# A change to a kernel

A Trainium2 kernel in Tile. Each change is traced through the code before it is run; then its result is given, and at the end why.

## The inputs

From the reference program:

~~~python
D_MODEL = 1024
BATCH = 1
SEQ = 256
DEPTH = 1
N_MIXERS = 3
GRID_W = 64
DEEPNORM_ALPHA = (2 * DEPTH) ** 0.25
DEEPNORM_BETA = (8 * DEPTH) ** -0.25
LN_EPS = 1e-5
GLA_HEADS = 4
GLA_KEY_DIM = D_MODEL // 2
GLA_VAL_DIM = D_MODEL
GLA_HEAD_K = GLA_KEY_DIM // GLA_HEADS
GLA_HEAD_V = GLA_VAL_DIM // GLA_HEADS
GLA_GATE_RANK = 16
GLA_TAU = 16.0
GLA_CHUNK = 64
GLA_NORM_EPS = 1e-6
GLA_IN_WIDTH = 2 * GLA_KEY_DIM + 2 * GLA_VAL_DIM + 2 * GLA_GATE_RANK
HYENA_ORDER = 2
HYENA_POS_EMB = 33
HYENA_FILTER_HIDDEN = 64
HYENA_DECAY_TARGET = 1e-2
HYENA_FAST_DECAY = 0.3
HYENA_SLOW_DECAY = 1.5
HYENA_WINDOW_SHIFT = 0.05
HYENA_FILTER_INIT = 0.05
NA_HEAD_DIM = 32
NA_HEADS = D_MODEL // NA_HEAD_DIM
NA_WIN_ROWS = 8
NA_WIN_COLS = 16
NA_QUERY_COLS = 16
NA_BAND_COLS = NA_WIN_COLS + NA_QUERY_COLS
N_EXPERTS = 32
TOP_K = 4
MOE_D_FF = D_MODEL
SWIGLU_ALPHA = 1.702
SWIGLU_LIMIT = 7.0
N_GLA_LAYERS = len(range(0, DEPTH, N_MIXERS))
N_NA_LAYERS = len(range(2, DEPTH, N_MIXERS))
~~~

The reference program's inputs, by name, type and shape:

~~~text
x: float32 [1, 256, 1024]
ln1_g: float32 [1, 1024]
ln1_b: float32 [1, 1024]
ln2_g: float32 [1, 1024]
ln2_b: float32 [1, 1024]
gla_w_in: float32 [1, 1024, 3104]
gla_gate_w2: float32 [1, 2, 16, 512]
gla_gate_b: float32 [1, 2, 512]
gla_norm_g: float32 [1, 256]
gla_w_out: float32 [1, 1024, 1024]
hy_w_in: float32 [0, 1024, 3072]
hy_b_in: float32 [0, 3072]
hy_conv_w: float32 [0, 3, 3072]
hy_conv_b: float32 [0, 3072]
hy_ffn_w1: float32 [0, 33, 64]
hy_ffn_b1: float32 [0, 64]
hy_sin_freq: float32 [0, 2, 64]
hy_ffn_w2: float32 [0, 64, 64]
hy_ffn_b2: float32 [0, 64]
hy_ffn_w3: float32 [0, 64, 4096]
hy_filt_bias: float32 [0, 2, 1024]
hy_w_out: float32 [0, 1024, 1024]
hy_b_out: float32 [0, 1024]
na_w_in: float32 [0, 1024, 3072]
na_b_in: float32 [0, 3072]
na_rpb: float32 [0, 32, 15, 31]
na_w_out: float32 [0, 1024, 1024]
na_b_out: float32 [0, 1024]
moe_router_w: float32 [1, 1024, 32]
moe_router_b: float32 [1, 32]
moe_w_gu: float32 [1, 32, 1024, 2048]
moe_b_gu: float32 [1, 32, 2048]
moe_w_down: float32 [1, 32, 1024, 1024]
moe_b_down: float32 [1, 32, 1024]
~~~

## The kernel

This version passes the check below.

~~~python
import concourse.bass as bass
import concourse.tile as tile
from concourse import mybir
from concourse._compat import with_exitstack
F32 = mybir.dt.float32
BF = mybir.dt.bfloat16
I32 = mybir.dt.int32
U32 = mybir.dt.uint32
U8 = mybir.dt.uint8
AF = mybir.ActivationFunctionType
OP = mybir.AluOpType
AX = mybir.AxisListType
L, D, P = 256, 1024, 128
H, DK, DV = 4, 128, 256
NE, TOPK, CAP = 32, 4, 64
WIN = 3104
ALPHA = 2.0 ** 0.25
NSLOT = 23
NCH = 12
@with_exitstack
def encoder_kernel(ctx, tc, x, ln1_g, ln1_b, ln2_g, ln2_b, w_in, gate_w2, gate_b, norm_g, w_out,
                   router_w, router_b, w_gu, b_gu, w_down, b_down, out):
    nc = tc.nc
    dve, act, pe, pool, sync = nc.vector, nc.scalar, nc.tensor, nc.gpsimd, nc.sync
    ring = ctx.enter_context(tc.tile_pool(name="ring", bufs=1))
    fixed = ctx.enter_context(tc.tile_pool(name="fixed", bufs=1))
    work = ctx.enter_context(tc.tile_pool(name="work", bufs=2))
    psum = ctx.enter_context(tc.tile_pool(name="psum", bufs=1, space=bass.MemoryType.PSUM))
    dpool = ctx.enter_context(tc.tile_pool(name="dpool", bufs=1, space=bass.MemoryType.DRAM))
    ctx.enter_context(tc.manual_schedule())
    def slot(i, name, shape=(P, 2048), dt=F32):
        return ring.tile(list(shape), dt, name=name, tag=f"s{i}")
    def keep(shape, name, dt=F32, tag=None):
        return fixed.tile(list(shape), dt, name=name, **({"tag": tag} if tag else {}))
    def bank(i, name, shape=(P, 512), dt=F32):
        return psum.tile(list(shape), dt, name=name, tag=f"b{i}")
    def dram(t, off, ap):
        return bass.AP(tensor=t.tensor, offset=t.offset + off, ap=ap)
    def mm(o, l, r, start, stop):
        pe.matmul(o, l, r, start=start, stop=stop, skip_group_check=True)
    def copy(i, o, a):
        if i:
            act.activation(o, a, AF.Copy)
        else:
            dve.tensor_copy(o, a)
    xs = slot(0, "xs", (P, 2, D))
    for t in range(2):
        for c in range(2):
            sync.dma_start(xs[:, t, c * 512:(c + 1) * 512], dram(x, t * P * D + c * 512, [[D, P], [1, 512]]))
    mis = slot(1, "mis")
    wgl = mis[:, 0:256].rearrange("p (k c) -> p k c", k=8)
    rw = mis[:, 256:512].rearrange("p (k c) -> p k c", k=8)
    ngb = mis[:, 768:1024]
    glow = mis[:33, 1024:1280]
    rbb = mis[:, 1536:1568]
    sum10 = mis[:, 1632:1696]
    lnT = mis[:, 1696:1712]
    lnr = mis[:16, 1712:1840]
    sync.dma_start(wgl, dram(w_in, 3072, [[WIN, P], [P * WIN, 8], [1, 32]]))
    wgf = keep((P, 256), "wgf")
    wg = wgf.rearrange("p (k c) -> p k c", k=8)
    gT = wgf[:NE, :]
    c10 = keep((P, 2 * NE), "c10")
    sg = keep((P, 3, D), "sg", tag="xp")
    w2p = sg[:33, 2, :].rearrange("p (d c) -> p d c", d=2)
    pool.memset(w2p, 0.0)
    pool.memset(glow[32:33], 1.0)
    for d in range(2):
        act.dma_start(w2p[d * 16:(d + 1) * 16, d, :], dram(gate_w2, d * 16 * 512, [[512, 16], [1, 512]]))
    act.dma_start(w2p[32:33], dram(gate_b, 0, [[1024, 1], [512, 2], [1, 512]]))
    def load_in(ss, col, name):
        ts = []
        for c in range(4):
            t = slot(ss[c], f"{name}{c}", (P, 2, 1024))
            sync.dma_start(t, dram(w_in, 2 * c * P * WIN + col, [[WIN, P], [P * WIN, 2], [1, 1024]]))
            ts.append(t)
        return ts
    wqk = load_in((2, 3, 4, 5), 0, "wqk")
    sync.dma_start(ngb, dram(norm_g, 0, [[0, P], [1, DV]]))
    sync.dma_start(rw, dram(router_w, 0, [[NE, P], [P * NE, 8], [1, NE]]))
    sync.dma_start(rbb, dram(router_b, 0, [[0, P], [1, NE]]))
    sync.dma_start(lnr[0:8], dram(ln1_g, 0, [[P, 8], [1, P]]))
    sync.dma_start(lnr[8:16], dram(ln1_b, 0, [[P, 8], [1, P]]))
    wv = load_in((6, 7, 8, 9), 1024, "wv")
    bg = slot(22, "bg", (96, 2 * D))
    bp = keep((96, 2 * D), "bp", BF)
    for r in range(3):
        sync.dma_start(bg[r * 32:(r + 1) * 32, :], dram(b_gu, 0, [[2 * D, NE], [1, 2 * D]]))
    ints = slot(19, "ints", (P, 10, P), I32)
    ji, jp, xor = (ints[:, i, :] for i in range(3))
    pool.iota(ji, pattern=[[1, P]], base=0, channel_multiplier=0)
    pool.iota(jp, pattern=[[0, P]], base=0, channel_multiplier=1)
    ident = keep((P, P), "ident")
    dve.tensor_tensor(ident, ji, jp, op=OP.is_equal)
    dve.tensor_tensor(xor, ji, jp, op=OP.bitwise_xor)
    alphai = work.tile([P, P], F32, name="alphai", tag="w")
    dve.tensor_scalar(alphai, ident, ALPHA, None, op0=OP.mult)
    tri = keep((P, P), "tri", BF)
    dve.tensor_tensor(tri, jp, ji, op=OP.is_lt)
    masks = keep((P, 7, P), "masks", U8, tag="wT")
    for i in range(7):
        mk = ints[:, 3 + i, :]
        dve.tensor_scalar(mk, xor, 1 << i, None, op0=OP.bitwise_and)
        pool.tensor_copy(masks[:, i, :], mk)
    ones = keep((P, P), "ones", BF)
    pool.memset(ones, 1.0)
    onesf = keep((P, P), "onesf")
    pool.memset(onesf, 1.0)
    iota32 = keep((P, NE), "iota32")
    pool.iota(iota32, pattern=[[1, NE]], base=0, channel_multiplier=0, allow_small_or_imprecise_dtypes=True)
    slots2 = keep((P, 2, CAP), "slots2")
    pool.iota(slots2, pattern=[[0, 2], [1, CAP]], base=1, channel_multiplier=0,
              allow_small_or_imprecise_dtypes=True)
    sel = keep((96, NE), "sel", BF)
    for r in range(3):
        dve.tensor_copy(sel[r * 32:(r + 1) * 32, :], ident[r * 32:(r + 1) * 32, r * 32:(r + 1) * 32])
    eps = keep((P, 2), "eps")
    pool.memset(eps[:, 0:1], 1e-6)
    pool.memset(eps[:, 1:2], 1e-5)
    dummy = keep((P, 1), "dummy")
    def preload(f):
        act.activation(dummy, eps[:, 0:1], f)
    xT = slot(10, "xT", (P, 8, L))
    n = 0
    for t in range(2):
        for kk in range(2):
            pb = bank(n % 4, "pxT")
            for k in range(4):
                pe.transpose(pb[:, k * P:(k + 1) * P], xs[:, t, (kk * 4 + k) * P:(kk * 4 + k + 1) * P], ident)
            copy(n % 2, xT[:, kk * 4:kk * 4 + 4, t * P:(t + 1) * P], pb.rearrange("p (k t) -> p k t", k=4))
            n += 1
    pg = bank(4, "pglow")
    for k in range(8):
        mm(pg[:32, :L], wgl[:, k, :], xT[:, k, :], k == 0, k == 7)
    dve.tensor_copy(glow[:32], pg[:32, :L])
    A = slot(11, "A", (P, 2, H, L))
    na = slot(12, "na", (P, 4, 512))
    av = A.rearrange("p d (a h) t -> p (d a) (h t)", a=2)
    def gate_logits():
        for i in range(4):
            d, hh = divmod(i, 2)
            pb = bank(i, "plog")
            for h in range(2):
                hd = hh * 2 + h
                mm(pb[:, h * L:(h + 1) * L], w2p[:, d, hd * DK:(hd + 1) * DK], glow, True, True)
            dve.tensor_scalar(av[:, i, :], pb, 0.0, None, op0=OP.min)
            dve.scalar_tensor_tensor(na[:, i, :], av[:, i, :], 2.0, pb, op0=OP.mult, op1=OP.subtract)
        for i in range(4):
            act.activation(na[:, i, :], na[:, i, :], AF.Exp)
        for i in range(4):
            act.activation(na[:, i, :], na[:, i, :], AF.Ln, bias=1.0)
            dve.tensor_sub(av[:, i, :], av[:, i, :], na[:, i, :])
        for i in range(4):
            act.activation(av[:, i, :], av[:, i, :], AF.Exp, scale=1.0 / 16.0)
    QT = slot(13, "QT", (P, 2, H, L))
    KT = slot(14, "KT", (P, 2, H, L))
    KQ = slot(15, "KQ", (P, 2, H, L))
    scale = DK ** -0.5
    gate_logits()
    for h in range(H):
        pb = bank(4 + h, "pqk")
        for j in range(2):
            for k in range(8):
                mm(pb[:, j * L:(j + 1) * L], wqk[k // 2][:, k % 2, j * 512 + h * DK:j * 512 + (h + 1) * DK],
                   xT[:, k, :], k == 0, k == 7)
        act.activation(KQ[:, 1, h, :], pb[:, :L], AF.Copy, scale=scale)
        act.activation(KQ[:, 0, h, :], pb[:, L:], AF.Copy)
        dve.tensor_copy(KT[:, 0, h, :], pb[:, L:])
        pool.tensor_copy(KT[:, 1, h, :], KQ[:, 0, h, :])
        for j, d in ((0, 1), (1, 0)):
            dve.tensor_mul(QT[:, j, h, :], KQ[:, 1, h, :], A[:, d, h, :])
    pool.tensor_copy(bp, bg)
    for r in (1, 2):
        q = slice(r * 32, (r + 1) * 32)
        for _ in range(r):
            pool.tensor_sub(bg[q], bg[q], bp[q])
            pool.tensor_copy(bp[q], bg[q])
    pt = bank(0, "plnT")
    pe.transpose(pt[:, :16], lnr, ident[:16, :16])
    dve.tensor_copy(lnT, pt[:, :16])
    wog = load_in((16, 17, 18, 19), 2048, "wog")
    vv = slot(20, "vv", (P, 2, D))
    jobs = [(wv, True, t, nn) for t in range(2) for nn in range(2)]
    jobs += [(wog, False, t, nn) for t in range(2) for nn in range(2)]
    proj = {"job": 0, "k": 0, "pb": None}
    def proj_step(count=None, until=None):
        while count is None or count > 0:
            if proj["job"] >= len(jobs) or (until is not None and proj["job"] >= until):
                return
            w, isv, t, nn = jobs[proj["job"]]
            k = proj["k"]
            if k == 0:
                proj["pb"] = bank(proj["job"] % 2, "pvo")
            pb = proj["pb"]
            mm(pb, xT[:, k, t * P:(t + 1) * P], w[k // 2][:, k % 2, nn * 512:(nn + 1) * 512], k == 0, k == 7)
            proj["k"] += 1
            if count is not None:
                count -= 1
            if k == 7:
                proj["k"] = 0
                proj["job"] += 1
                cs = slice(nn * 512, (nn + 1) * 512)
                if isv:
                    act.activation(vv[:, t, cs], pb, AF.Copy)
                else:
                    sgs = sg[:, t, cs]
                    act.activation(sgs, pb, AF.Sigmoid)
                    dve.tensor_mul(sgs, sgs, pb)
                    pool.tensor_mul(sgs.rearrange("p (h v) -> p h v", h=2),
                                    sgs.rearrange("p (h v) -> p h v", h=2),
                                    ngb[:, None, :].to_broadcast([P, 2, DV]))
    AT = keep((P, 2, H, 2, P), "AT", tag="sw")
    TT = [A, sg[:, 2, :].rearrange("p (d h m) -> p d h m", d=2, h=H)]
    tts = keep((P, D), "tts", tag="ya")
    off = 0
    for lev in range(2, 8):
        w = 2 * H * (L >> lev)
        TT.append(tts[:, off:off + w].rearrange("p (d h m) -> p d h m", d=2, h=H))
        off += w
    def qview(h, half, b):
        base = QT[:, 0, h, half * P:(half + 1) * P]
        ap = [list(base.ap[0]), [2 * b, P // (2 * b)], [H * L + b, 2]]
        if b > 1:
            ap.append([1, b])
        return bass.AP(tensor=base.tensor, offset=base.offset, ap=ap)
    scb = {}
    def score_level(lev):
        for hh in range(2):
            pb = bank(2 + (2 * (lev + 1) + hh) % 4, "psc")
            scb[lev, hh] = pb
            for h in range(2):
                hd = hh * 2 + h
                for half in range(2):
                    o = pb[:, (h * 2 + half) * P:(h * 2 + half + 1) * P]
                    kk = KQ[:, 0, hd, half * P:(half + 1) * P]
                    mm(o, kk, KQ[:, 1, hd, half * P:(half + 1) * P] if lev < 0 else qview(hd, half, 1 << lev),
                       True, True)
    def score_store(lev):
        for hh in range(2):
            dst = AT[:, 0, hh * 2:hh * 2 + 2].rearrange("p h a t -> p (h a) t")
            src = scb[lev, hh].rearrange("p (a t) -> p a t", a=4)
            if lev < 0:
                dve.tensor_copy(dst, src)
            else:
                dve.copy_predicated(dst, masks[:, lev:lev + 1, :].to_broadcast([P, 4, P]), src)
    def advance(lev):
        b = 1 << lev
        tv = TT[lev].rearrange("p d h (m s) -> p d (h m) s", s=2)
        g = H * L // (2 * b)
        def decay(T, j, s, d):
            v = T[:, j].rearrange("p h (m s r) -> p (h m) s r", s=2, r=b)[:, :, s, :]
            dve.tensor_mul(v, v, tv[:, d, :, 1 - s:2 - s].to_broadcast([P, g, b]))
        for j in range(2):
            decay(KT, j, j, j)
        if lev < 6:
            for j in range(2):
                kv, kc = (T.rearrange("p h (m s r) -> p (h m) s r", s=2, r=2 * b)[:, :, j, :]
                          for T in (KT[:, j], KQ[:, 0]))
                act.activation(kc, kv, AF.Copy)
        decay(QT, 1, 1, 0)
        decay(QT, 0, 0, 1)
        t2 = TT[lev + 1].rearrange("p d h m -> p d (h m)")
        dve.tensor_mul(t2, tv[:, :, :, 0], tv[:, :, :, 1])
        score_store(lev)
    dve.tensor_mul(wg, rw, lnT[:, 0:8][:, :, None].to_broadcast([P, 8, NE]))
    dve.tensor_reduce(sum10[:, :NE], wg.rearrange("p k e -> p e k"), axis=AX.X, op=OP.add)
    dve.tensor_mul(rw, rw, lnT[:, 8:16][:, :, None].to_broadcast([P, 8, NE]))
    dve.tensor_reduce(sum10[:, NE:], rw.rearrange("p k e -> p e k"), axis=AX.X, op=OP.add)
    score_level(-1)
    score_store(-1)
    for lev in range(7):
        score_level(lev)
        advance(lev)
        proj_step(5)
    pt = bank(6, "pc10")
    mm(pt[:, :64], onesf, sum10, True, True)
    dve.tensor_copy(c10, pt[:, :64])
    dve.tensor_add(c10[:, NE:], c10[:, NE:], rbb)
    wo = []
    for c in range(4):
        t = slot(2 + c, f"wo{c}", (P, 4, 512))
        sync.dma_start(t, dram(w_out, (c % 2) * 4 * P * D + (c // 2) * 512, [[D, P], [P * D, 4], [1, 512]]))
        wo.append(t)
    for jt in range(2):
        pb = bank(6 + jt, "poff")
        for h in range(H):
            js, is_ = slice(jt * P, (jt + 1) * P), slice((1 - jt) * P, (2 - jt) * P)
            mm(pb[:, h * P:(h + 1) * P], KT[:, jt, h, js], QT[:, 1 - jt, h, is_], True, True)
        copy(jt, AT[:, 1, :, jt, :], pb.rearrange("p (h t) -> p h t", h=H))
    proj_step(until=6)
    ss = work.tile([P, 2, H], F32, name="ss", bufs=1)
    rstd = work.tile([P, 2, H], F32, name="rstd", bufs=1)
    o2 = slot(13, "o2", (P, 2, D))
    o2T = slot(14, "o2T", (P, 8, L))
    po = {}
    def values(t):
        for hh in range(2):
            pb = po[t, hh] = bank(2 + t * 2 + hh, "po")
            for h in range(2):
                hd = hh * 2 + h
                for jt in range(2):
                    lhs = AT[:, 0, hd, t, :] if jt == t else AT[:, 1, hd, jt, :]
                    mm(pb[:, h * DV:(h + 1) * DV], lhs, vv[:, jt, hd * DV:(hd + 1) * DV], jt == 0, jt == 1)
            for h in range(2):
                hd = hh * 2 + h
                act.activation(o2[:, t, hd * DV:(hd + 1) * DV], pb[:, h * DV:(h + 1) * DV], AF.Square,
                               accum_out=ss[:, t, hd:hd + 1])
        act.activation(rstd[:, t], ss[:, t], AF.Sqrt, scale=1.0 / DV, bias=eps[:, 0:1])
        dve.reciprocal(rstd[:, t], rstd[:, t])
    def gated(t):
        for hd in range(H):
            cs = slice(hd * DV, (hd + 1) * DV)
            dve.scalar_tensor_tensor(o2[:, t, cs], po[t, hd // 2][:, (hd % 2) * DV:(hd % 2 + 1) * DV],
                                     rstd[:, t, hd:hd + 1], sg[:, t, cs], op0=OP.mult, op1=OP.mult)
    def turn_o(t):
        for kk in range(2):
            pb = bank(6 + kk, "poT")
            for k in range(4):
                kb = kk * 4 + k
                pe.transpose(pb[:, k * P:(k + 1) * P], o2[:, t, kb * P:(kb + 1) * P], ident)
            copy(kk, o2T[:, kk * 4:kk * 4 + 4, t * P:(t + 1) * P], pb.rearrange("p (k t) -> p k t", k=4))
    values(0)
    gated(0)
    proj_step(until=7)
    turn_o(0)
    values(1)
    proj_step(until=8)
    gated(1)
    preload(AF.Sqrt)
    zl = keep((P, 2, D), "zl", tag="sw")
    zT = zl[:, 0, :].rearrange("p (k t) -> p k t", k=8)
    ln1 = (zl[:, 1, :], keep((P, D), "ln1b", tag="ya"))
    act.dma_start(ln1[0], dram(ln1_g, 0, [[0, P], [1, D]]))
    act.dma_start(ln1[1], dram(ln1_b, 0, [[0, P], [1, D]]))
    ph = {}
    def out_proj(t, nn, k0=0, k1=8):
        if k0 == 0:
            ph[t, nn] = bank(((0, 1), (2, 3))[t][nn], "ph")
        for k in range(k0, k1):
            mm(ph[t, nn], o2T[:, k, t * P:(t + 1) * P], wo[2 * nn + k // 4][:, k % 4, :], k == 0, k == 7)
    x1 = xs
    xp = keep((P, 2, 3, D), "xp", BF, tag="xp")
    lnst = work.tile([P, 2, 2, 6], F32, name="lnst", bufs=1)
    mv = work.tile([P, 2, 2], F32, name="mv", bufs=1)
    rs = work.tile([P, 2], F32, name="rs", bufs=1)
    posp = keep((P, 2, NE), "posp")
    gate = keep((P, 2, NE), "gate")
    mask = keep((P, 2, NE), "mask", BF)
    eqs = keep((P, 2, TOPK, NE), "eqs", tag="wT")
    dfs = work.tile([P, 2, TOPK], F32, name="dfs", bufs=1)
    exs = work.tile([P, 2, TOPK], F32, name="exs", bufs=1)
    sm = work.tile([P, 2], F32, name="sm", bufs=1)
    pl = {}
    def residual(t, nn):
        cs = slice(nn * 512, (nn + 1) * 512)
        dve.scalar_tensor_tensor(xs[:, t, cs], xs[:, t, cs], ALPHA, ph[t, nn], op0=OP.mult, op1=OP.add)
        dve.bn_stats(lnst[:, t, nn, :], xs[:, t, cs])
    def turn_z(t, nn):
        pb = bank(6 + nn, "pzT")
        for k in range(4):
            kb = nn * 4 + k
            pe.transpose(pb[:, k * P:(k + 1) * P], xs[:, t, kb * P:(kb + 1) * P], ident)
        act.activation(zT[:, nn * 4:nn * 4 + 4, :], pb.rearrange("p (k t) -> p k t", k=4), AF.Copy)
    def stats(t):
        dve.bn_aggr(mv[:, t, :], lnst[:, t])
        act.activation(rs[:, t:t + 1], mv[:, t, 1:2], AF.Sqrt, bias=eps[:, 1:2])
    def inverse(t):
        dve.reciprocal(rs[:, t:t + 1], rs[:, t:t + 1])
    def router(t):
        pl[t] = bank(4 + t, "plg")
        for k in range(8):
            mm(pl[t][:, :NE], zT[:, k, :], wg[:, k, :], k == 0, k == 7)
    def centred(t, nn):
        cs = slice(nn * 512, (nn + 1) * 512)
        dve.scalar_tensor_tensor(x1[:, t, cs], xs[:, t, cs], mv[:, t, 0:1], ln1[0][:, cs],
                                 op0=OP.subtract, op1=OP.mult)
    def normed(t, nn):
        cs = slice(nn * 512, (nn + 1) * 512)
        dve.scalar_tensor_tensor(x1[:, t, cs], x1[:, t, cs], rs[:, t:t + 1], ln1[1][:, cs],
                                 op0=OP.mult, op1=OP.add)
        act.activation(xp[:, t, 0, cs], x1[:, t, cs], AF.Copy)
    def split(t, nn, eng=dve):
        cs = slice(nn * 512, (nn + 1) * 512)
        rest = zT[:, nn * 4:nn * 4 + 4, :].rearrange("p k t -> p (k t)") if t else bank(6 + nn, "prest")
        eng.tensor_sub(rest, x1[:, t, cs], xp[:, t, 0, cs])
        act.activation(xp[:, t, 1, cs], rest, AF.Copy)
        return lambda: eng.tensor_sub(xp[:, t, 2, cs], rest, xp[:, t, 1, cs])
    def top(t):
        lg = work.tile([P, NE], F32, name="lg")
        dve.tensor_scalar(lg, c10[:, :NE], mv[:, t, 0:1], None, op0=OP.mult)
        dve.tensor_sub(lg, pl[t][:, :NE], lg)
        dve.scalar_tensor_tensor(lg, lg, rs[:, t:t + 1], c10[:, NE:], op0=OP.mult, op1=OP.add)
        mx = work.tile([P, 8], F32, name="mx")
        dve.max(mx, lg)
        mi = work.tile([P, 8], U32, name="mi")
        dve.max_index(mi, mx, lg)
        mf = work.tile([P, TOPK], F32, name="mf")
        dve.tensor_copy(mf, mi[:, :TOPK])
        dve.tensor_tensor(eqs[:, t], iota32[:, None, :].to_broadcast([P, TOPK, NE]),
                          mf[:, :, None].to_broadcast([P, TOPK, NE]), op=OP.is_equal)
        with nc.allow_low_precision(reason="0 or 1"):
            dve.tensor_reduce(mask[:, t, :], eqs[:, t].rearrange("p k e -> p e k"), axis=AX.X, op=OP.add)
        pp = bank(4 + t, "ppos")
        if t:
            mm(pp[:, :NE], ones, mask[:, 0, :], True, False)
        mm(pp[:, :NE], tri, mask[:, t, :], t == 0, True)
        def rest():
            dve.scalar_tensor_tensor(posp[:, t, :], pp[:, :NE], 1.0, mask[:, t, :], op0=OP.add, op1=OP.mult)
            dve.tensor_scalar(dfs[:, t], mx[:, :TOPK], mx[:, 0:1], None, op0=OP.subtract)
        return rest
    def gates(t):
        act.activation(exs[:, t], dfs[:, t], AF.Exp, accum_out=sm[:, t:t + 1])
        dve.reciprocal(sm[:, t:t + 1], sm[:, t:t + 1])
        dve.tensor_scalar(exs[:, t], exs[:, t], sm[:, t:t + 1], None, op0=OP.mult)
        dve.tensor_mul(eqs[:, t], eqs[:, t], exs[:, t][:, :, None].to_broadcast([P, TOPK, NE]))
        dve.tensor_reduce(gate[:, t, :], eqs[:, t].rearrange("p k e -> p e k"), axis=AX.X, op=OP.add)
    acc = {}
    def start_acc(t):
        for nn in range(2):
            acc[t * 2 + nn] = bank(t * 2 + nn, "acc")
            mm(acc[t * 2 + nn], alphai, x1[:, t, nn * 512:(nn + 1) * 512], True, False)
    out_proj(0, 0, 0, 6)
    turn_o(1)
    out_proj(0, 0, 6, 8)
    residual(0, 0)
    out_proj(1, 0)
    residual(1, 0)
    out_proj(0, 1, 0, 4)
    turn_z(0, 0)
    out_proj(0, 1, 4, 8)
    residual(0, 1)
    stats(0)
    out_proj(1, 1, 0, 2)
    turn_z(0, 1)
    centred(0, 0)
    centred(0, 1)
    inverse(0)
    out_proj(1, 1, 2, 4)
    normed(0, 0)
    normed(0, 1)
    router(0)
    f0, f1 = split(0, 0), split(0, 1)
    out_proj(1, 1, 4, 6)
    turn_z(1, 0)
    out_proj(1, 1, 6, 8)
    f0()
    f1()
    tail = top(0)
    residual(1, 1)
    start_acc(0)
    turn_z(1, 1)
    stats(1)
    router(1)
    tail()
    centred(1, 0)
    centred(1, 1)
    inverse(1)
    normed(1, 0)
    normed(1, 1)
    f0 = split(1, 0, pool)
    f1 = split(1, 1)
    start_acc(1)
    tail = top(1)
    f0()
    f1()
    tail()
    bdn = keep((NE, D), "bdn")
    act.dma_start(bdn, dram(b_down, 0, [[D, NE], [1, D]]))
    order = [21, 12, 11, 6, 7, 8, 9, 22, 15, 20, 10, 16, 17, 18, 19, 1, 2, 3, 13, 4, 5, 14, 0]
    assert sorted(order) == list(range(NSLOT))
    chunks = {}
    nload = [0]
    def weight(s, name, e, c, last=False):
        if last and c >= 8:
            t = slot(s, name, (P, 4, 512))
            h, j = divmod(c - 8, 2)
            sync.dma_start(t, dram(w_down, e * D * D + j * 4 * P * D + h * 512, [[D, P], [P * D, 4], [1, 512]]))
            return t
        if c < 8:
            t = slot(s, name, (P, 2 * D))
            src = dram(w_gu, 0, [[2 * D, P], [1, 2 * D]])
            o = c * P * 2 * D
            big = D * 2 * D
        else:
            t = slot(s, name, (P, 2, D))
            src = dram(w_down, 0, [[D, P], [P * D, 2], [1, D]])
            o = (c - 8) * 2 * P * D
            big = D * D
        src = bass.AP(tensor=src.tensor, offset=src.offset + o + e * big, ap=[list(a) for a in src.ap])
        sync.dma_start(t, src)
        return t
    def next_slot():
        order.append(order.pop(0))
        return order[-1]
    late = {}
    def load_next():
        i = nload[0]
        if i == NCH * (NE - 5) and "ln2" not in late:
            if "rows" in late:
                late["ln2"] = slot(order.pop(0), "ln2", (P, 2, D))
                return
            late["rows"] = rows = slot(order.pop(0), "rows", (2, D))
            act.dma_start(rows[0:1], dram(ln2_g, 0, [[D, 1], [1, D]]))
            act.dma_start(rows[1:2], dram(ln2_b, 0, [[D, 1], [1, D]]))
        elif i < NCH * NE:
            chunks[i] = weight(next_slot(), f"w{i}", i // NCH, i % NCH, i // NCH == NE - 1)
            nload[0] += 1
    sw = keep((P, 4, 512), "sw", tag="sw")
    xg = sw[:, 3, :].rearrange("p (k s) -> p k s", k=8)
    ya = keep((P, 2, 512), "ya", tag="ya")
    y, aT = ya[:, 0, :], ya[:, 1, :]
    wT = keep((P, L), "wT", tag="wT")
    turn = [0]
    def misc(name):
        turn[0] ^= 1
        return bank(6 + turn[0], name)
    def gather(pcol, outer=False):
        oh = work.tile([P, 2, CAP], BF, name="oh")
        for t in range(2):
            dve.tensor_scalar(oh[:, t, :], slots2[:, 0, :], pcol(t), None, op0=OP.is_equal)
        pb = misc("pxg")
        parts = [(k, i) for k in range(8) for i in range(6)]
        if outer:
            parts = [(k, i) for i in range(6) for k in range(8)]
        for k, i in parts:
            mm(pb[:, k * CAP:(k + 1) * CAP], xp[:, i // 3, i % 3, k * P:(k + 1) * P], oh[:, i // 3, :],
               i == 0 and (k == 0 or not outer), i == 5)
        return lambda: act.activation(sw[:, 3, :], pb, AF.Copy)
    def combine_w(pcol, gcol):
        pb = misc("pW")
        for t in range(2):
            w = work.tile([P, 2, CAP], F32, name="w", tag="w")
            dve.tensor_scalar(w, slots2, pcol(t), gcol(t), op0=OP.is_equal, op1=OP.mult)
            pe.transpose(pb[:, t * P:(t + 1) * P], w.rearrange("p a s -> p (a s)"), ident)
        return lambda: act.activation(wT, pb[:, :L], AF.Copy)
    def first_product(chunk, bias, after=None, between=None):
        pgl = [bank(4 + i, f"pgu{i}") for i in range(2)]
        for c in range(4):
            bias(pgl[c // 2][(c % 2) * 64:(c % 2) * 64 + 64, :], c)
        for k in range(8):
            w = chunk(k)
            for c in range(4):
                mm(pgl[c // 2][(c % 2) * 64:(c % 2) * 64 + 64, :], xg[:, k, :], w[:, c * 512:(c + 1) * 512],
                   False, k == 7)
            if after:
                after()
            if between:
                between(k)
        return pgl
    def swiglu(pgl, fill):
        g, s, l = (sw[:, i, :] for i in range(3))
        dve.tensor_scalar(g, pgl[0], 7.0, None, op0=OP.min)
        act.activation(s, g, AF.Sigmoid, scale=1.702)
        dve.tensor_scalar(l, pgl[1], 7.0, -7.0, op0=OP.min, op1=OP.max)
        dve.scalar_tensor_tensor(l, l, 1.0, g, op0=OP.add, op1=OP.mult)
        for f in fill:
            f()
        pb = misc("paT")
        for c in range(4):
            if c % 2 == 0:
                cs = slice(c * P, (c + 2) * P)
                dve.tensor_mul(s[:, cs], l[:, cs], s[:, cs])
            pe.transpose(pb[:, c * P:(c + 1) * P], s[:, c * P:(c + 1) * P], ident)
        act.activation(aT, pb, AF.Copy)
    def second_product(chunk, after=None):
        py = misc("py")
        for c in range(4):
            w = chunk(8 + c)
            for j in range(2):
                kk = 2 * c + j
                a0 = (kk % 4) * P + (kk // 4) * CAP
                for h in range(2):
                    mm(py[h * 64:(h + 1) * 64, :], aT[:, a0:a0 + CAP], w[:, j, h * 512:(h + 1) * 512],
                       kk == 0, kk == 7)
            if after:
                after()
        act.activation(y, py, AF.Copy)
    def last_product(chunk, after):
        ys = (y, sw[:, 3, :])
        for h in range(2):
            py = misc("py")
            for c in range(2):
                w = chunk(8 + 2 * h + c)
                for j in range(4):
                    a0 = j * P + c * CAP
                    mm(py[(j % 2) * 64:(j % 2) * 64 + 64, :], aT[:, a0:a0 + CAP], w[:, j, :],
                       c == 0 and j < 2, c == 1 and j > 1)
            act.activation(ys[h], py, AF.Copy)
        for h in range(2):
            for t in range(2):
                mm(acc[t * 2 + h], wT[:, t * P:(t + 1) * P], ys[h], False, True)
            after(h)
    def scatter(last=False):
        for t in range(2):
            for h in range(2):
                mm(acc[t * 2 + h], wT[h * 64:(h + 1) * 64, t * P:(t + 1) * P], y[h * 64:(h + 1) * 64, :], False, last)
    def pcol(e):
        return lambda t: posp[:, t, e:e + 1]
    def gcol(e):
        return lambda t: gate[:, t, e:e + 1]
    for _ in range(NSLOT):
        load_next()
    gather(pcol(0), True)()
    gates(0)
    gates(1)
    preload(AF.Sigmoid)
    cnt = keep((1, 8), "cnt", I32)
    def overflow():
        hold = order[:3]
        many = nc.values_load(cnt[0:1, 0:1], min_val=0, max_val=L)
        with tc.If(many > CAP):
            cols = dpool.tile([2, 2, P, NE], F32, name="cols")
            for j, src in ((0, posp), (1, gate)):
                for t in range(2):
                    sync.dma_start(cols[j, t], src[:, t, :])
            with tc.For_i(0, NE, 1) as e:
                pg = work.tile([P, 2, 2], F32, name="pg", bufs=1)
                row = slot(hold[2], "row", (1, 2 * D))
                with nc.allow_non_contiguous_dma(reason="a column"):
                    for j in range(2):
                        for t in range(2):
                            base = cols[j, t]
                            sync.dma_start(pg[:, j, t:t + 1],
                                           bass.AP(tensor=base.tensor, offset=base.offset + e, ap=[[NE, P], [1, 1]]))
                sync.dma_start(row, bass.AP(tensor=b_gu.tensor, offset=b_gu.offset + e * (2 * D),
                                            ap=[[2 * D, 1], [1, 2 * D]]))
                for r in range(1, L // CAP):
                    dve.tensor_scalar(pg[:, 0, :], pg[:, 0, :], float(CAP), None, op0=OP.subtract)
                    p_, g_ = (lambda t: pg[:, 0, t:t + 1]), (lambda t: pg[:, 1, t:t + 1])
                    gather(p_)()
                    combine_w(p_, g_)()
                    def chunk(c):
                        return weight(hold[c % 2], f"o{r}_{c}", e, c)
                    pgl = first_product(chunk, lambda o, c: mm(o, onesf[0:1, :CAP], row[:, c * 512:(c + 1) * 512],
                                                               True, False))
                    swiglu(pgl, [])
                    second_product(chunk)
                    scatter()
    e_over = 16
    pending = False
    for e in range(NE):
        fill = []
        end = e == NE - 1
        def early(k):
            if k == 3:
                scatter()
            if k == 4:
                combine_w(pcol(e), gcol(e))()
        pgl = first_product(lambda c: chunks[NCH * e + c],
                            lambda o, c: mm(o, sel[:, e:e + 1].to_broadcast([96, CAP]),
                                            bp[:, c * 512:(c + 1) * 512], True, False), load_next,
                            early if end else None)
        if end:
            swiglu(pgl, [])
            break
        if pending:
            scatter()
        if e == 0:
            for t in range(2):
                pt = bank(7, "pgT")
                pe.transpose(pt[:NE, :P], gate[:, t, :], ident)
                act.activation(gT[:, t * P:(t + 1) * P], pt[:NE, :P], AF.Copy)
            pc = bank(7, "pcnt")
            for t in range(2):
                mm(pc[:1, :NE], ones[:, :1], mask[:, t, :], t == 0, t == 1)
            cmax = keep((1, 8), "cmax")
            dve.max(cmax, pc[:1, :NE])
            dve.tensor_copy(cnt, cmax)
        if e == 1:
            for t in range(2):
                for nn in range(2):
                    mm(acc[t * 2 + nn], gT[:, t * P:(t + 1) * P], bdn[:, nn * 512:(nn + 1) * 512], False, False)
        fill.append(combine_w(pcol(e), gcol(e)))
        if e != e_over:
            fill.append(gather(pcol(e + 1)))
        swiglu(pgl, fill)
        if e == e_over:
            second_product(lambda c: chunks[NCH * e + c])
            load_next()
            scatter()
            overflow()
            for _ in range(3):
                load_next()
            gather(pcol(e + 1))()
        else:
            second_product(lambda c: chunks[NCH * e + c], load_next)
        pending = e != e_over
        if e == NE - 3:
            rows, ln2 = late["rows"], late["ln2"]
            for j in range(2):
                for c in range(2):
                    pb = misc("pln2")
                    mm(pb, ident[0:2, j:j + 1].to_broadcast([2, P]), rows[:, c * 512:(c + 1) * 512], True, True)
                    act.activation(ln2[:, j, c * 512:(c + 1) * 512], pb, AF.Copy)
    preload(AF.Sqrt)
    st2 = work.tile([P, 2, 2, 6], F32, name="st2", bufs=1)
    mv2 = work.tile([P, 2, 2], F32, name="mv2", bufs=1)
    rs2 = work.tile([P, 2], F32, name="rs2", bufs=1)
    nb2 = work.tile([P, 1], F32, name="nb2", bufs=1)
    z = slot(next_slot(), "z", (P, 2, D))
    halves = [slice(0, 512), slice(512, 1024)]
    def stats2(h):
        for t in range(2):
            dve.bn_stats(st2[:, t, h, :], acc[t * 2 + h])
            if h:
                dve.bn_aggr(mv2[:, t, :], st2[:, t])
                act.activation(rs2[:, t:t + 1], mv2[:, t, 1:2], AF.Sqrt, bias=eps[:, 1:2])
    def store(t, a, b):
        sync.dma_start(dram(out, t * P * D + a, [[D, P], [1, b - a]]), z[:, t, a:b])
    def spread(t, h):
        dve.scalar_tensor_tensor(z[:, t, halves[h]], acc[t * 2 + h], mv2[:, t, 0:1], ln2[:, 0, halves[h]],
                                 op0=OP.subtract, op1=OP.mult)
    def shift(t, h):
        dve.scalar_tensor_tensor(z[:, t, halves[h]], z[:, t, halves[h]], rs2[:, t:t + 1], ln2[:, 1, halves[h]],
                                 op0=OP.mult, op1=OP.add)
    last_product(lambda c: chunks[NCH * (NE - 1) + c], stats2)
    dve.reciprocal(rs2[:, 1:2], rs2[:, 1:2])
    dve.scalar_tensor_tensor(nb2, mv2[:, 1, 0:1], -1.0, rs2[:, 1:2], op0=OP.mult, op1=OP.mult)
    zh = z[:, 1, halves[1]]
    act.activation(zh, acc[3], AF.Identity, scale=rs2[:, 1:2], bias=nb2)
    pool.tensor_mul(zh, zh, ln2[:, 0, halves[1]])
    pool.tensor_add(zh, zh, ln2[:, 1, halves[1]])
    dve.reciprocal(rs2[:, 0:1], rs2[:, 0:1])
    spread(0, 0)
    spread(0, 1)
    shift(0, 0)
    shift(0, 1)
    store(0, 0, D)
    spread(1, 0)
    shift(1, 0)
    store(1, 0, 512)
    store(1, 512, D)
_INS = ['x', 'ln1_g', 'ln1_b', 'ln2_g', 'ln2_b', 'gla_w_in', 'gla_gate_w2', 'gla_gate_b', 'gla_norm_g',
        'gla_w_out', 'moe_router_w', 'moe_router_b', 'moe_w_gu', 'moe_b_gu', 'moe_w_down', 'moe_b_down']
_OUT = (1, L, D)
def kernel(**inputs):
    import numpy as _np
    import concourse.bacc as _bacc
    from concourse.bass_utils import run_bass_kernel_spmd as _run
    nc = _bacc.Bacc("TRN2", target_bir_lowering=False, num_devices=1, dynamic_dma_scratch_size=64)
    arrays, args = {}, []
    for name in _INS:
        a = _np.ascontiguousarray(inputs[name])
        arrays[f"in_{name}_dram"] = a
        args.append(nc.dram_tensor(f"in_{name}_dram", a.shape, mybir.dt.from_np(a.dtype), kind="ExternalInput").ap())
    args.append(nc.dram_tensor("out_0_dram", _OUT, F32, kind="ExternalOutput").ap())
    with tile.TileContext(nc) as tc:
        encoder_kernel(tc, *args)
    r = _run(nc, [arrays], core_ids=[0])
    return r.results[0]["out_0_dram"]
~~~

## The check

Each version is built for the chip and then run in the instruction-level simulator with its race detector on. The run must end, and the outputs must be finite and agree with the reference within bounds. A version can fail by a data race, a semaphore race, a deadlock, NaN or inf, wrong values, a read of memory that it has not written, or a refusal by the build. The simulator fills memory that was never written with NaN and refuses most reads of bytes that still belong to an earlier tile. Tile gives a tile its slot at its first write; tiles of one tag take their slots in the order in which the code first writes them, while other ready work may be reordered; a deadlock over slots is found when the kernel is built.

## Change 1, to the kernel above

~~~diff
--- before.py
+++ after.py
@@ -4,6 +4,7 @@
 from concourse._compat import with_exitstack
 F32 = mybir.dt.float32
 BF = mybir.dt.bfloat16
+F32R = mybir.dt.float32r
 I32 = mybir.dt.int32
 U32 = mybir.dt.uint32
 U8 = mybir.dt.uint8
@@ -38,11 +39,61 @@
         return bass.AP(tensor=t.tensor, offset=t.offset + off, ap=ap)
     def mm(o, l, r, start, stop):
         pe.matmul(o, l, r, start=start, stop=stop, skip_group_check=True)
+    def mm3(o, lh, ll, rh, rl, start, stop):
+        mm(o, lh, rh, start, False)
+        mm(o, lh, rl, False, False)
+        mm(o, ll, rh, False, stop)
+    def cleave(src, hi, lo, eng):
+        act.activation(hi, src, AF.Copy)
+        eng.tensor_sub(lo, src, hi.bitcast(F32))
+    def cleave_w(src, sh, sl, name, eng):
+        hi, lo = (slot(i, name + p, (P, 2, 1024), F32R) for i, p in ((sh, "h"), (sl, "l")))
+        cleave(src, hi, lo, eng)
+        return hi, lo
     def copy(i, o, a):
         if i:
             act.activation(o, a, AF.Copy)
         else:
             dve.tensor_copy(o, a)
+    order = [11, 9, 18, 19, 5, 21, 2, 10, 22, 1, 20, 13, 3, 8, 16, 7, 17, 6, 12, 4, 14, 15, 0]
+    assert sorted(order) == list(range(NSLOT))
+    chunks = {}
+    nload = [0]
+    def weight(s, name, e, c, last=False):
+        if last and c >= 8:
+            t = slot(s, name, (P, 4, 512))
+            h, j = divmod(c - 8, 2)
+            sync.dma_start(t, dram(w_down, e * D * D + j * 4 * P * D + h * 512, [[D, P], [P * D, 4], [1, 512]]))
+            return t
+        if c < 8:
+            t = slot(s, name, (P, 2 * D))
+            src = dram(w_gu, 0, [[2 * D, P], [1, 2 * D]])
+            o = c * P * 2 * D
+            big = D * 2 * D
+        else:
+            t = slot(s, name, (P, 2, D))
+            src = dram(w_down, 0, [[D, P], [P * D, 2], [1, D]])
+            o = (c - 8) * 2 * P * D
+            big = D * D
+        src = bass.AP(tensor=src.tensor, offset=src.offset + o + e * big, ap=[list(a) for a in src.ap])
+        sync.dma_start(t, src)
+        return t
+    def next_slot():
+        order.append(order.pop(0))
+        return order[-1]
+    late = {}
+    def load_next():
+        i = nload[0]
+        if i == NCH * (NE - 5) and "ln2" not in late:
+            if "rows" in late:
+                late["ln2"] = slot(order.pop(0), "ln2", (P, 2, D))
+                return
+            late["rows"] = rows = slot(order.pop(0), "rows", (2, D))
+            act.dma_start(rows[0:1], dram(ln2_g, 0, [[D, 1], [1, D]]))
+            act.dma_start(rows[1:2], dram(ln2_b, 0, [[D, 1], [1, D]]))
+        elif i < NCH * NE:
+            chunks[i] = weight(next_slot(), f"w{i}", i // NCH, i % NCH, i // NCH == NE - 1)
+            nload[0] += 1
     xs = slot(0, "xs", (P, 2, D))
     for t in range(2):
         for c in range(2):
@@ -82,10 +133,6 @@
     sync.dma_start(lnr[0:8], dram(ln1_g, 0, [[P, 8], [1, P]]))
     sync.dma_start(lnr[8:16], dram(ln1_b, 0, [[P, 8], [1, P]]))
     wv = load_in((6, 7, 8, 9), 1024, "wv")
-    bg = slot(22, "bg", (96, 2 * D))
-    bp = keep((96, 2 * D), "bp", BF)
-    for r in range(3):
-        sync.dma_start(bg[r * 32:(r + 1) * 32, :], dram(b_gu, 0, [[2 * D, NE], [1, 2 * D]]))
     ints = slot(19, "ints", (P, 10, P), I32)
     ji, jp, xor = (ints[:, i, :] for i in range(3))
     pool.iota(ji, pattern=[[1, P]], base=0, channel_multiplier=0)
@@ -120,19 +167,24 @@
     dummy = keep((P, 1), "dummy")
     def preload(f):
         act.activation(dummy, eps[:, 0:1], f)
-    xT = slot(10, "xT", (P, 8, L))
+    wgs = [slot(21, "wgs", (P, 2, 8, 32), F32R)[:, i] for i in range(2)]
+    xT = (slot(10, "xTh", (P, 8, L), F32R), slot(22, "xTl", (P, 8, L), F32R))
     n = 0
     for t in range(2):
         for kk in range(2):
             pb = bank(n % 4, "pxT")
             for k in range(4):
                 pe.transpose(pb[:, k * P:(k + 1) * P], xs[:, t, (kk * 4 + k) * P:(kk * 4 + k + 1) * P], ident)
-            copy(n % 2, xT[:, kk * 4:kk * 4 + 4, t * P:(t + 1) * P], pb.rearrange("p (k t) -> p k t", k=4))
+            hi, lo = (v[:, kk * 4:kk * 4 + 4, t * P:(t + 1) * P] for v in xT)
+            cleave(pb.rearrange("p (k t) -> p k t", k=4), hi, lo, dve)
             n += 1
+            if n == 1:
+                cleave(wgl, wgs[0], wgs[1], pool)
     pg = bank(4, "pglow")
     for k in range(8):
-        mm(pg[:32, :L], wgl[:, k, :], xT[:, k, :], k == 0, k == 7)
+        mm3(pg[:32, :L], wgs[0][:, k, :], wgs[1][:, k, :], xT[0][:, k, :], xT[1][:, k, :], k == 0, k == 7)
     dve.tensor_copy(glow[:32], pg[:32, :L])
+    wqk[0] = cleave_w(wqk[0], 16, 19, "wqk0", pool)
     A = slot(11, "A", (P, 2, H, L))
     na = slot(12, "na", (P, 4, 512))
     av = A.rearrange("p d (a h) t -> p (d a) (h t)", a=2)
@@ -145,8 +197,10 @@
                 mm(pb[:, h * L:(h + 1) * L], w2p[:, d, hd * DK:(hd + 1) * DK], glow, True, True)
             dve.tensor_scalar(av[:, i, :], pb, 0.0, None, op0=OP.min)
             dve.scalar_tensor_tensor(na[:, i, :], av[:, i, :], 2.0, pb, op0=OP.mult, op1=OP.subtract)
+        wqk[1] = cleave_w(wqk[1], 17, 2, "wqk1", dve)
         for i in range(4):
             act.activation(na[:, i, :], na[:, i, :], AF.Exp)
+        wqk[2] = cleave_w(wqk[2], 18, 3, "wqk2", dve)
         for i in range(4):
             act.activation(na[:, i, :], na[:, i, :], AF.Ln, bias=1.0)
             dve.tensor_sub(av[:, i, :], av[:, i, :], na[:, i, :])
@@ -157,49 +211,70 @@
     KQ = slot(15, "KQ", (P, 2, H, L))
     scale = DK ** -0.5
     gate_logits()
+    wqk[3] = cleave_w(wqk[3], 20, 4, "wqk3", dve)
+    pqk = [bank(4 + h, "pqk") for h in range(H)]
+    for c in range(4):
+        hi, lo = wqk[c]
+        for h in range(H):
+            for j in range(2):
+                cs = slice(j * 512 + h * DK, j * 512 + (h + 1) * DK)
+                for kk in range(2):
+                    k = 2 * c + kk
+                    mm3(pqk[h][:, j * L:(j + 1) * L], hi[:, kk, cs], lo[:, kk, cs], xT[0][:, k, :], xT[1][:, k, :],
+                        j == 0 and k == 0, k == 7)
+        if c == 1:
+            pt = bank(0, "plnT")
+            pe.transpose(pt[:, :16], lnr, ident[:16, :16])
+            dve.tensor_copy(lnT, pt[:, :16])
+            dve.tensor_mul(wg, rw, lnT[:, 0:8][:, :, None].to_broadcast([P, 8, NE]))
+            dve.tensor_reduce(sum10[:, :NE], wg.rearrange("p k e -> p e k"), axis=AX.X, op=OP.add)
+            dve.tensor_mul(rw, rw, lnT[:, 8:16][:, :, None].to_broadcast([P, 8, NE]))
+            dve.tensor_reduce(sum10[:, NE:], rw.rearrange("p k e -> p e k"), axis=AX.X, op=OP.add)
+        if c == 2:
+            pt = bank(1, "pc10")
+            mm(pt[:, :64], onesf, sum10, True, True)
+            dve.tensor_copy(c10, pt[:, :64])
+            dve.tensor_add(c10[:, NE:], c10[:, NE:], rbb)
+    wv[0] = cleave_w(wv[0], 16, 5, "wv0", dve)
     for h in range(H):
-        pb = bank(4 + h, "pqk")
-        for j in range(2):
-            for k in range(8):
-                mm(pb[:, j * L:(j + 1) * L], wqk[k // 2][:, k % 2, j * 512 + h * DK:j * 512 + (h + 1) * DK],
-                   xT[:, k, :], k == 0, k == 7)
+        pb = pqk[h]
         act.activation(KQ[:, 1, h, :], pb[:, :L], AF.Copy, scale=scale)
         act.activation(KQ[:, 0, h, :], pb[:, L:], AF.Copy)
         dve.tensor_copy(KT[:, 0, h, :], pb[:, L:])
         pool.tensor_copy(KT[:, 1, h, :], KQ[:, 0, h, :])
         for j, d in ((0, 1), (1, 0)):
             dve.tensor_mul(QT[:, j, h, :], KQ[:, 1, h, :], A[:, d, h, :])
-    pool.tensor_copy(bp, bg)
-    for r in (1, 2):
-        q = slice(r * 32, (r + 1) * 32)
-        for _ in range(r):
-            pool.tensor_sub(bg[q], bg[q], bp[q])
-            pool.tensor_copy(bp[q], bg[q])
-    pt = bank(0, "plnT")
-    pe.transpose(pt[:, :16], lnr, ident[:16, :16])
-    dve.tensor_copy(lnT, pt[:, :16])
-    wog = load_in((16, 17, 18, 19), 2048, "wog")
+    wv[1] = cleave_w(wv[1], 17, 6, "wv1", dve)
+    wog = load_in((19, 21, 2, 12), 2048, "wog")
+    bg = slot(4, "bg", (96, 2 * D))
+    bp = keep((96, 2 * D), "bp", BF)
+    for r in range(3):
+        sync.dma_start(bg[r * 32:(r + 1) * 32, :], dram(b_gu, 0, [[2 * D, NE], [1, 2 * D]]))
+    def bias_part(i):
+        if i == 0:
+            act.activation(bp, bg, AF.Copy)
+        else:
+            r = max(1, i - 1)
+            q = slice(r * 32, (r + 1) * 32)
+            for q in ([slice(32, 64), slice(64, 96)] if i == 1 else [slice(64, 96)]):
+                pool.tensor_sub(bg[q], bg[q], bp[q])
+                act.activation(bp[q], bg[q], AF.Copy)
     vv = slot(20, "vv", (P, 2, D))
-    jobs = [(wv, True, t, nn) for t in range(2) for nn in range(2)]
-    jobs += [(wog, False, t, nn) for t in range(2) for nn in range(2)]
-    proj = {"job": 0, "k": 0, "pb": None}
-    def proj_step(count=None, until=None):
-        while count is None or count > 0:
-            if proj["job"] >= len(jobs) or (until is not None and proj["job"] >= until):
-                return
-            w, isv, t, nn = jobs[proj["job"]]
-            k = proj["k"]
-            if k == 0:
-                proj["pb"] = bank(proj["job"] % 2, "pvo")
-            pb = proj["pb"]
-            mm(pb, xT[:, k, t * P:(t + 1) * P], w[k // 2][:, k % 2, nn * 512:(nn + 1) * 512], k == 0, k == 7)
-            proj["k"] += 1
-            if count is not None:
-                count -= 1
-            if k == 7:
-                proj["k"] = 0
-                proj["job"] += 1
-                cs = slice(nn * 512, (nn + 1) * 512)
+    vob = (0, 1, 6, 7)
+    pvo = {}
+    def proj(w, c, isv):
+        hi, lo = w
+        for i in range(4):
+            t, nn = divmod(i, 2)
+            cs = slice(nn * 512, (nn + 1) * 512)
+            if c == 0:
+                pvo[i] = bank(vob[i], "pvo")
+            for kk in range(2):
+                k = 2 * c + kk
+                mm3(pvo[i], xT[0][:, k, t * P:(t + 1) * P], xT[1][:, k, t * P:(t + 1) * P],
+                    hi[:, kk, cs], lo[:, kk, cs], k == 0, k == 7)
+            if c == 3:
+                pb = pvo[i]
                 if isv:
                     act.activation(vv[:, t, cs], pb, AF.Copy)
                 else:
@@ -262,40 +337,69 @@
         t2 = TT[lev + 1].rearrange("p d h m -> p d (h m)")
         dve.tensor_mul(t2, tv[:, :, :, 0], tv[:, :, :, 1])
         score_store(lev)
-    dve.tensor_mul(wg, rw, lnT[:, 0:8][:, :, None].to_broadcast([P, 8, NE]))
-    dve.tensor_reduce(sum10[:, :NE], wg.rearrange("p k e -> p e k"), axis=AX.X, op=OP.add)
-    dve.tensor_mul(rw, rw, lnT[:, 8:16][:, :, None].to_broadcast([P, 8, NE]))
-    dve.tensor_reduce(sum10[:, NE:], rw.rearrange("p k e -> p e k"), axis=AX.X, op=OP.add)
+    wo = []
+    def load_wo(s):
+        c = len(wo)
+        t = slot(s, f"wo{c}", (P, 4, 512))
+        sync.dma_start(t, dram(w_out, (c % 2) * 4 * P * D + (c // 2) * 512, [[D, P], [P * D, 4], [1, 512]]))
+        wo.append(t)
+    def cleave_wo(c, sh, sl):
+        hi, lo = (slot(i, f"wo{p}{c}", (P, 4, 512), F32R) for i, p in ((sh, "h"), (sl, "l")))
+        cleave(wo[c], hi, lo, pool)
+        wo[c] = (hi, lo)
     score_level(-1)
     score_store(-1)
     for lev in range(7):
         score_level(lev)
         advance(lev)
-        proj_step(5)
-    pt = bank(6, "pc10")
-    mm(pt[:, :64], onesf, sum10, True, True)
-    dve.tensor_copy(c10, pt[:, :64])
-    dve.tensor_add(c10[:, NE:], c10[:, NE:], rbb)
-    wo = []
-    for c in range(4):
-        t = slot(2 + c, f"wo{c}", (P, 4, 512))
-        sync.dma_start(t, dram(w_out, (c % 2) * 4 * P * D + (c // 2) * 512, [[D, P], [P * D, 4], [1, 512]]))
-        wo.append(t)
+        if lev == 0:
+            load_next()
+        if lev < 2:
+            wv[lev + 2] = cleave_w(wv[lev + 2], *((18, 7), (3, 8))[lev], f"wv{lev + 2}", dve)
+        elif lev < 6:
+            wog[lev - 2] = cleave_w(wog[lev - 2], *((16, 5), (17, 6), (18, 19), (21, 2))[lev - 2], f"wog{lev - 2}",
+                                    dve)
+        if lev < 3:
+            bias_part(lev)
+        if lev < 4:
+            proj(wv[lev], lev, True)
+        else:
+            proj(wog[lev - 4], lev - 4, False)
+        if lev == 1:
+            load_next()
+        elif lev == 2:
+            load_wo(7)
+            load_wo(4)
+        elif lev == 3:
+            cleave_wo(0, 3, 8)
+        elif lev == 4:
+            cleave_wo(1, 16, 7)
+            load_wo(4)
+            load_wo(5)
+        elif lev == 5:
+            cleave_wo(2, 17, 6)
+        elif lev == 6:
+            load_next()
+            load_next()
+            cleave_wo(3, 12, 4)
+            load_next()
     for jt in range(2):
-        pb = bank(6 + jt, "poff")
+        pb = bank(2 + jt, "poff")
         for h in range(H):
             js, is_ = slice(jt * P, (jt + 1) * P), slice((1 - jt) * P, (2 - jt) * P)
             mm(pb[:, h * P:(h + 1) * P], KT[:, jt, h, js], QT[:, 1 - jt, h, is_], True, True)
         copy(jt, AT[:, 1, :, jt, :], pb.rearrange("p (h t) -> p h t", h=H))
-    proj_step(until=6)
+    proj(wog[3], 3, False)
+    for _ in range(4):
+        load_next()
     ss = work.tile([P, 2, H], F32, name="ss", bufs=1)
     rstd = work.tile([P, 2, H], F32, name="rstd", bufs=1)
     o2 = slot(13, "o2", (P, 2, D))
-    o2T = slot(14, "o2T", (P, 8, L))
+    o2T = (slot(14, "o2Th", (P, 8, L), F32R), slot(15, "o2Tl", (P, 8, L), F32R))
     po = {}
     def values(t):
         for hh in range(2):
-            pb = po[t, hh] = bank(2 + t * 2 + hh, "po")
+            pb = po[t, hh] = bank(4 - t * 2 + hh, "po")
             for h in range(2):
                 hd = hh * 2 + h
                 for jt in range(2):
@@ -318,13 +422,12 @@
             for k in range(4):
                 kb = kk * 4 + k
                 pe.transpose(pb[:, k * P:(k + 1) * P], o2[:, t, kb * P:(kb + 1) * P], ident)
-            copy(kk, o2T[:, kk * 4:kk * 4 + 4, t * P:(t + 1) * P], pb.rearrange("p (k t) -> p k t", k=4))
+            hi, lo = (v[:, kk * 4:kk * 4 + 4, t * P:(t + 1) * P] for v in o2T)
+            cleave(pb.rearrange("p (k t) -> p k t", k=4), hi, lo, dve)
     values(0)
     gated(0)
-    proj_step(until=7)
+    values(1)
     turn_o(0)
-    values(1)
-    proj_step(until=8)
     gated(1)
     preload(AF.Sqrt)
     zl = keep((P, 2, D), "zl", tag="sw")
@@ -337,7 +440,8 @@
         if k0 == 0:
             ph[t, nn] = bank(((0, 1), (2, 3))[t][nn], "ph")
         for k in range(k0, k1):
-            mm(ph[t, nn], o2T[:, k, t * P:(t + 1) * P], wo[2 * nn + k // 4][:, k % 4, :], k == 0, k == 7)
+            hi, lo = (v[:, k % 4, :] for v in wo[2 * nn + k // 4])
+            mm3(ph[t, nn], o2T[0][:, k, t * P:(t + 1) * P], o2T[1][:, k, t * P:(t + 1) * P], hi, lo, k == 0, k == 7)
     x1 = xs
     xp = keep((P, 2, 3, D), "xp", BF, tag="xp")
     lnst = work.tile([P, 2, 2, 6], F32, name="lnst", bufs=1)
@@ -466,45 +570,6 @@
     tail()
     bdn = keep((NE, D), "bdn")
     act.dma_start(bdn, dram(b_down, 0, [[D, NE], [1, D]]))
-    order = [21, 12, 11, 6, 7, 8, 9, 22, 15, 20, 10, 16, 17, 18, 19, 1, 2, 3, 13, 4, 5, 14, 0]
-    assert sorted(order) == list(range(NSLOT))
-    chunks = {}
-    nload = [0]
-    def weight(s, name, e, c, last=False):
-        if last and c >= 8:
-            t = slot(s, name, (P, 4, 512))
-            h, j = divmod(c - 8, 2)
-            sync.dma_start(t, dram(w_down, e * D * D + j * 4 * P * D + h * 512, [[D, P], [P * D, 4], [1, 512]]))
-            return t
-        if c < 8:
-            t = slot(s, name, (P, 2 * D))
-            src = dram(w_gu, 0, [[2 * D, P], [1, 2 * D]])
-            o = c * P * 2 * D
-            big = D * 2 * D
-        else:
-            t = slot(s, name, (P, 2, D))
-            src = dram(w_down, 0, [[D, P], [P * D, 2], [1, D]])
-            o = (c - 8) * 2 * P * D
-            big = D * D
-        src = bass.AP(tensor=src.tensor, offset=src.offset + o + e * big, ap=[list(a) for a in src.ap])
-        sync.dma_start(t, src)
-        return t
-    def next_slot():
-        order.append(order.pop(0))
-        return order[-1]
-    late = {}
-    def load_next():
-        i = nload[0]
-        if i == NCH * (NE - 5) and "ln2" not in late:
-            if "rows" in late:
-                late["ln2"] = slot(order.pop(0), "ln2", (P, 2, D))
-                return
-            late["rows"] = rows = slot(order.pop(0), "rows", (2, D))
-            act.dma_start(rows[0:1], dram(ln2_g, 0, [[D, 1], [1, D]]))
-            act.dma_start(rows[1:2], dram(ln2_b, 0, [[D, 1], [1, D]]))
-        elif i < NCH * NE:
-            chunks[i] = weight(next_slot(), f"w{i}", i // NCH, i % NCH, i // NCH == NE - 1)
-            nload[0] += 1
     sw = keep((P, 4, 512), "sw", tag="sw")
     xg = sw[:, 3, :].rearrange("p (k s) -> p k s", k=8)
     ya = keep((P, 2, 512), "ya", tag="ya")
@@ -598,7 +663,7 @@
         return lambda t: posp[:, t, e:e + 1]
     def gcol(e):
         return lambda t: gate[:, t, e:e + 1]
-    for _ in range(NSLOT):
+    while nload[0] < NSLOT:
         load_next()
     gather(pcol(0), True)()
     gates(0)
~~~

### Trace

1. The diff in order.
- `F32R`, `mm3`, `cleave`, `cleave_w`: each fp32 operand is split into a float32r high and low part; three matmuls replace one.
- `order`, `weight`, `next_slot`, `late`, `load_next` move to the top, with a new slot order.
- `bg` leaves slot 22 for slot 4; `bp` is built later by `bias_part`.
- `wgs` on tag s21; `xT` becomes `xTh` in slot 10 and `xTl` in slot 22; the gate product uses `mm3` into bank 4.
- `wqk` is split over slots (16,19), (17,2), (18,3), (20,4); `pqk` fills banks 4 to 7 chunk by chunk.
- The `lnT`, `sum10` and `c10` work moves into the `pqk` loop, on banks 0 and 1.
- `proj` is redone on banks 0, 1, 6, 7; `wv[2]`, `wv[3]`, `wog` and `wo` are split among the levels, with early `load_next` calls.
- `poff` moves to banks 2 and 3, `po` to banks 4, 5 then 2, 3; `o2T` takes slots 14 and 15; `out_proj` uses `mm3`.
- The initial load loop becomes `while nload[0] < NSLOT`.

2. `cleave` first. `act.activation(hi, src, AF.Copy)` writes `hi`; `eng.tensor_sub(lo, src, hi.bitcast(F32))` reads it back and writes `lo`. With `eng` pool, is any source in PSUM? The pool calls take `wgl`, `wqk[0]` and `wo[c]`, all SBUF. The PSUM sources (`pxT`, `poT`) go through `dve`, with one PSUM input and one SBUF input. The Trainium skill's PSUM page bars GpSimd from PSUM and allows VectorE one PSUM tensor input, so both kinds of call are legal.

3. Is the float32r pairing consistent? In each `mm3` both sides are `hi` or `lo` tiles declared `F32R`, each written by ScalarE, VectorE or GpSimd with that output dtype. The Trainium skill does not say what further check a builder makes on them. No printed line mixes float32r with fp32 in one matmul.

4. `wgs`. The line is `wgs = [slot(21, "wgs", (P, 2, 8, 32), F32R)[:, i] for i in range(2)]`. How many tiles does this make? The call to `slot` stands inside the element expression, so it runs once per `i`.
- i = 0: `ring.tile(..., tag="s21")` gives tile W0, and `wgs[0]` is W0[:, 0].
- i = 1: a second `ring.tile(..., tag="s21")` gives tile W1, and `wgs[1]` is W1[:, 1].

The shape `(P, 2, 8, 32)` has room for both halves in one tile, yet each view lies in a different tile. The pool `ring` has `bufs=1`, so s21 holds one live tile.

5. Who writes and reads them? When n is 1, `cleave(wgl, wgs[0], wgs[1], pool)` runs.
- `act.activation(wgs[0], wgl, Copy)` is the first write of W0, which takes s21; nothing was there before.
- `pool.tensor_sub(wgs[1], wgl, wgs[0].bitcast(F32))` is the first write of W1, and it needs s21. It also reads W0.

Then for k = 0 to 7, `mm3(pg[:32, :L], wgs[0][:, k, :], wgs[1][:, k, :], ...)` issues three matmuls, reading W0, W0 and W1.

6. Can W0 be released before W1's first write? A tile's release depends on all its accessors. W0's accessors are the copy, the subtraction itself, and 16 matmuls from k = 0 to k = 7. The subtraction cannot begin until W0 is released, and W0 is not released until the subtraction has read it. That is a cycle of one instruction on itself.

There is a second cycle: at k = 0 the third matmul reads W1, so it waits for the subtraction; the k = 1 to k = 7 reads of W0 follow it on TensorE; and the subtraction waits for those reads. Neither cycle depends on timing.

7. Would a second slot or another order rescue it? s21 has one buffer, and the tag `f"s{i}"` is shared by every later tile of slot 21. Tiles of the tag are first written in code order, W0 then W1, so nothing can be swapped. W1's write cannot avoid the wait, because W0 still has readers after it. The wait has no way to be met.

8. Does `cleave_w` carry the same fault? `hi, lo = (slot(i, name + p, ...) for i, p in ((sh, "h"), (sl, "l")))` also calls `slot` twice, but with different indices, for example 16 and 19. `cleave_wo` is the same, with 3 and 8. Neither has it. `xT` uses slots 10 and 22 by explicit calls, and `o2T` uses 14 and 15.

9. Remaining slot reuse, front half. `wqk1l` takes slot 2 after `wqk0` raw was read by its split; `wqk2l` takes 3 after `wqk1` raw; `wqk3l` takes 4 after `wqk2` raw. `wv0` goes to (16,5), after `wqk0h`'s matmuls and `wqk3` raw. `wog` loads into 19, 21, 2, 12, whose holders `wqk0l`, `wgs`, `wqk1l` and `na` have had their last readers in code.

10. Levels, by hand.
- Level 0: w0 to slot 11, after `advance(0)` read `A`; `wv2` to (18,7).
- Level 2: `wog0` to (16,5) after `proj(wv[0])`; `load_wo(4)` follows the last `bias_part`.
- Level 4: `wo1` splits to (16,7) after `proj(wog[0])`; wo2 goes to 4 and wo3 to 5.
- Level 6: w2 and w3 go to 18 and 19 after `proj(wog[2])`; `cleave_wo(3, 12, 4)` reads slot 5, then w4 goes to 5.
- After `proj(wog[3])`: slots 21, 2, 10, 22.

That makes 9 loads, and the while loop adds 14, for 23 = `NSLOT`. Each reuse follows the old tile's last access in code.

11. PSUM groups. In `pqk`, start is set only for j = 0, k = 0. Would j = 1 add to stale data? The first matmul clears the whole bank's bits, so the first write of columns 256 to 511 overwrites, as the Trainium skill's PSUM page states for a matmul without `first_mm` on clear bits. The `pvo` banks 0, 1, 6, 7 are apart from `psc` on 2 to 5 and `poff` on 2, 3.

12. `bias_part`. i = 1 subtracts once on partitions 32–64 and 64–96; i = 2 once more on 64–96. The totals are one and two, as in the removed loop.

13. Weighing. The other hunks close on slots, banks and arithmetic. The certain fault is the pair of s21 tiles: `pool.tensor_sub` into W1 waits on the release of W0, which it and the following `mm3` calls still read. It comes at the first gate product and is met on every schedule. A slot cycle is found when the kernel is built, so the forecast is a deadlock; a builder objection to a float32r operand is the lesser alternative.

Verdict before the run: it deadlocks (chance of passing: 4 in 100).

### Result

The version deadlocked.

~~~text
DeadlockException: Deadlock detected!
Tile wgs_149 (needed by I-160, InstTensorTensor from kernel.py::48) is waiting for a slot of tag 's21' of pool 'ring' (bufs=1); all of that tag's slots are held by wgs_148.
If the tiles on a line above must be live at the same time, raise bufs= for their tag or give some of them another tag.
  line 812, in kernel: with tile.TileContext(nc) as tc:
~~~

## Trying a fix

Steps 4 to 6 found this fault: wgs_148 is W0, wgs_149 is W1, and I-160 is the `pool.tensor_sub` traced there, waiting on tag s21 with bufs=1. The repair must call `slot` once; steps 8 to 10 show no second instance.

~~~diff
--- before.py
+++ after.py
@@ -168,5 +168,6 @@
     def preload(f):
         act.activation(dummy, eps[:, 0:1], f)
-    wgs = [slot(21, "wgs", (P, 2, 8, 32), F32R)[:, i] for i in range(2)]
+    wgt = slot(21, "wgs", (P, 2, 8, 32), F32R)
+    wgs = [wgt[:, i] for i in range(2)]
     xT = (slot(10, "xTh", (P, 8, L), F32R), slot(22, "xTl", (P, 8, L), F32R))
     n = 0
~~~

Both halves now lie in one tile of 512 elements per partition, well inside slot 21, so the subtraction needs no second slot. The next holder, `wog1`, is loaded after the last gate matmul. Every other reuse of a `ring` slot, recounted, follows its old tile's last access, and the loads still total 23. What remains is anything the deadlock hid: a refusal of a float32r operand, or a value out of bounds. Passing is likelier than not. Chance of passing: 80 in 100.

The patched version passed the check.

The run confirms that one tile on s21 builds and that, with the split operands and the slot reuse, the outputs agree with the reference within bounds; the patched version was not run on a chip. The patch cures the fault, gives up no part of the change and adds no order: the subtraction still waits for the copy and for the load of `wgl`, whose results it reads. The try says that the repair must call `slot` once, which is too strict: two calls with different slot numbers that are free at that point, as in `cleave_w`, would also end the wait over s21. The printed code shows no other place to mend.

## Why change 1 failed

A tile keeps its slot until its last access, so where a tag has one buffer, a second tile's first write must not itself read the first tile, nor come before a later use of it that waits for that write or follows, on an engine whose order is fixed, as here by `manual_schedule`, an instruction that does. This rests on `bufs=1`, the tag per slot number and the slot rule given with the check. Before the change the gate product read `wgl` straight from `mis`, and slot 21 held nothing until the first expert weight.

On a chip. The build stops while the instructions are being ordered, so no program exists and nothing reaches a chip.

The trace in hindsight. The forecast was right, by the real cause. Steps 4 to 6 decided it and hold, as does the count in step 6, "16 matmuls from k = 0 to k = 7": two of three in each `mm3`, over 8 trips. Step 13 names the waiting subtraction rightly but places it at the first gate product; it stands before the gate matmuls, in the loop that fills `xT`.

Step 3 left open whether the builder objects to the float32r operands; the patched version, which keeps them, passed, so that doubt is settled for the check. The load count of step 10 stands: 9 early loads and 14 more make 23. The run as a whole agrees with the slots, banks and arithmetic of steps 9 to 12, though it tested none of those hunks alone.

To carry over. When a tile allocation sits inside a comprehension or loop, count how many tiles it makes against the `bufs` of their tag, and check whether the first write of a tile beyond that number reads the tile whose slot it needs, or comes before a later use of that tile that waits for that write or follows, on an engine whose order is fixed, as by `manual_schedule`, an instruction that does.
